# A change to a kernel

A Trainium2 kernel in Tile. Each change is traced through the code before it is run; then its result is given, and at the end why.

## The inputs

From the reference program:

~~~python
D_MODEL = 1024
BATCH = 1
SEQ = 256
DEPTH = 2
CHUNK = 64
Q_BLOCK = 128
N_A_LAYERS = DEPTH // 2
N_B_LAYERS = DEPTH - N_A_LAYERS
D_FF = 2816
D_RNN = D_MODEL
N_LRU_BLOCKS = 8
LRU_BLOCK = D_RNN // N_LRU_BLOCKS
CONV_WIDTH = 4
LRU_C = 8.0
N_HEADS = 8
HEAD_DIM = D_MODEL // (2 * N_HEADS)
ROPE_THETA = 10000.0
EPS = 1e-6
SUBLN_EPS = 1e-5
kernel_name = "hybrid_rglru_diffattn_yoco_macaron"
~~~

The reference program's inputs, by name, type and shape:

~~~text
x: float32 [1, 256, 1024]
ffn1_norm: float32 [2, 1024]
ffn1_w_gate: float32 [2, 1024, 2816]
ffn1_w_up: float32 [2, 1024, 2816]
ffn1_w_down: float32 [2, 2816, 1024]
ffn2_norm: float32 [2, 1024]
ffn2_w_gate: float32 [2, 1024, 2816]
ffn2_w_up: float32 [2, 1024, 2816]
ffn2_w_down: float32 [2, 2816, 1024]
mix_norm: float32 [2, 1024]
rec_w_in: float32 [1, 1024, 2048]
rec_conv_w: float32 [1, 4, 1024]
rec_conv_b: float32 [1, 1024]
rec_w_a: float32 [1, 8, 128, 128]
rec_b_a: float32 [1, 1024]
rec_w_x: float32 [1, 8, 128, 128]
rec_b_x: float32 [1, 1024]
rec_lambda: float32 [1, 1024]
rec_w_out: float32 [1, 1024, 1024]
kv_norm: float32 [1024]
w_k: float32 [1024, 1024]
w_v: float32 [1024, 1024]
k_norm: float32 [64]
lambda_k1: float32 [64]
lambda_k2: float32 [64]
attn_w_q: float32 [1, 1024, 1024]
q_norm: float32 [1, 64]
lambda_q1: float32 [1, 64]
lambda_q2: float32 [1, 64]
sub_norm: float32 [1, 128]
attn_w_o: float32 [1, 1024, 1024]
~~~

## The kernel

This version passes the check below.

~~~python
import math
from contextlib import ExitStack
import numpy as np
import concourse.bass as bass
import concourse.bacc as bacc
import concourse.tile as tile
from concourse import mybir
from concourse.bass_utils import run_bass_kernel_spmd
from concourse._compat import with_exitstack
F32 = mybir.dt.float32
F32R = mybir.dt.float32r
BF16 = mybir.dt.bfloat16
AF = mybir.ActivationFunctionType
ALU = mybir.AluOpType
AX = mybir.AxisListType
P = 128
D = 1024
KD = 8
T = 256
NT = 2
FF = 2816
NF = 22
NH = 8
HD = 64
EPS = 1e-6
SUBLN_EPS = 1e-5
FG = 2
REC_STEPS = (
    "W R0s W R1s R2s R3s R4m L0a L1a R5s R6m W L2s L3s R7s G0m D0 L4m L5m L6m L7a G1s E0 E1 G2m E2 "
    "G3s M0 E3 D1 H4a M1 M2 E4 M3 H6m O0 M4 E5 M5 W W O1 E6 M6 E7 O2 O3 M7"
).split()
ATT_STEPS = (
    "Q0mm K0ss K1mm S0mm S1mm Q1ss V0mm A0 S2ms S3ms A2 V1sm S4mm S5mm O0 A4 O1 O2 A6 O3 O4 O5"
).split()
REC_OUT = "0m 1m 23m 45m 67s"
ATT_OUT = "0m 1m 23m 45m 67s"
TABLE = {AF.Silu: "silu", AF.Sigmoid: "sigmoid", AF.Exp: "exp", AF.Tanh: "exp", AF.Sqrt: "sqrt",
         AF.Gelu_apprx_tanh: "gelu"}
LAMBDA_INIT = 0.8 - 0.6 * math.exp(-0.3 * 1)
V_F1 = (0, 8)
V_F2 = (16, 24)
V_MIX = (32, 40)
V_KV = 48
V_CW = 56
V_CB = 88
V_BA = 96
V_BX = 104
V_SUB = 112
V_LAM = 113
NV = 121
R_COS = 384
R_SIN = 512
NR = 640
RW = 2048
GW = 1024
RB = 3
GB = 6
DA = 1
SA = 2
DM = (8, 8, 8, 7)
MB = 4
SB = 2
AB = 2
B_GU = NF * KD * 2
B_DN = NF * KD
B_FFN = B_GU + B_DN
O_FFN0 = 0
O_AX = O_FFN0 + B_FFN
O_REC = O_AX + 16
O_FFN1 = O_REC + 192
O_FFN2 = O_FFN1 + B_FFN
O_QKV = O_FFN2 + B_FFN
O_FFN3 = O_QKV + 256
NBLK = O_FFN3 + B_FFN
NRAW = NBLK // 16
O_FFN = (O_FFN0, O_FFN1, O_FFN2, O_FFN3)
def offsets(steps, o):
    at = {}
    for step in steps:
        size = {"R": KD, "G": KD, "P": 2 * KD, "H": 2 * KD, "O": KD, "Q": 4 * KD, "K": 4 * KD, "V": 4 * KD}.get(step[0], 0)
        if size:
            at[step[:2]] = o
            o += size
    at["end"] = o
    return at
@with_exitstack
def trunk(ctx: ExitStack, tc, xT, wts, vec, rows, eye, out):
    nc = tc.nc
    const = ctx.enter_context(tc.tile_pool(name="const", bufs=1))
    act = ctx.enter_context(tc.tile_pool(name="act", bufs=1))
    wk = ctx.enter_context(tc.tile_pool(name="wk", bufs=2))
    raws = ctx.enter_context(tc.tile_pool(name="raws", bufs=RB))
    wsp = ctx.enter_context(tc.tile_pool(name="wsp", bufs=GB))
    psm = ctx.enter_context(tc.tile_pool(name="psm", bufs=MB, space=bass.MemoryType.PSUM))
    psa = ctx.enter_context(tc.tile_pool(name="psa", bufs=AB, space=bass.MemoryType.PSUM))
    xa = const.tile([P, KD + KD * T], F32, name="xa")
    x = [xa[:, KD + k * T:KD + (k + 1) * T] for k in range(KD)]
    vt = const.tile([P, NV], F32, name="vt")
    rw = const.tile([P, NR], F32, name="rw")
    ident = const.tile([P, P], F32, name="ident")
    ones = const.tile([P, P], F32, name="ones")
    mhalf = const.tile([P, 16], F32, name="mhalf")
    ebase = const.tile([P, 8], F32, name="ebase")
    granules = {}
    raw_tiles = {}
    load = {}
    def fetch(r):
        raw_tiles[r] = raw = raws.tile([P, RW], F32, name="raw")
        if r < 2:
            for q in range(2):
                h = q * GW + GW // 2
                first = r == 0 and q == 0
                if first:
                    nc.sync.dma_start(out=raw[:, 0:h], in_=wts[r][:, 0:h])
                c = slice(KD * (not first) + (4 * r + 2 * q) * T, KD + (4 * r + 2 * q + 2) * T)
                nc.sync.dma_start(out=xa[:, c], in_=xT[:, c])
                c = slice(h if first else q * GW, (q + 1) * GW)
                nc.sync.dma_start(out=raw[:, c], in_=wts[r][:, c])
        else:
            load["last"] = nc.sync.dma_start(out=raw, in_=wts[r])
    def split(g, run=lambda fn, **kw: fn(**kw)):
        r, gidx = g // 2, g % 2
        if r not in raw_tiles:
            fetch(r)
        raw = raw_tiles[r]
        if r == O_AX // 16:
            if gidx == 0:
                load["ax"] = act.tile([P, 2, RW], F32R, name="xk")
            hi = load["ax"][:, 0, gidx * GW:(gidx + 1) * GW]
            lo = load["ax"][:, 1, gidx * GW:(gidx + 1) * GW]
        else:
            hi = wsp.tile([P, GW], F32R, name="whi")
            lo = wsp.tile([P, GW], F32R, name="wlo")
        n = 2 if g == 0 else 1
        w = GW // n
        for q in range(n):
            a = raw[:, gidx * GW + q * w:gidx * GW + (q + 1) * w]
            c = slice(q * w, (q + 1) * w)
            run(nc.scalar.copy, out=hi[:, c], in_=a)
            nc.vector.tensor_tensor(out=lo[:, c], in0=a, in1=hi[:, c].bitcast(F32), op=ALU.subtract)
        granules[g] = (hi, lo)
    def wblk(b, n=1):
        for r in range(b // 16, min(b // 16 + 1 + DA, NRAW)):
            if r not in raw_tiles:
                fetch(r)
        for g in range(b // 8, min(b // 8 + 1 + SA, 2 * NRAW, 2 * (b // 16 + 1 + DA))):
            if g not in granules:
                split(g)
        hi, lo = granules[b // 8]
        c = slice((b % 8) * P, (b % 8 + n) * P)
        return hi[:, c], lo[:, c]
    def mm2(ps, b, xs, start, stop):
        wh, wl = wblk(b)
        nc.tensor.matmul(out=ps, lhsT=wh, rhs=xs, start=start, stop=False)
        nc.tensor.matmul(out=ps[:, 0, :], lhsT=wl, rhs=xs[:, 0, :], start=False, stop=stop)
    def mm3(ps, b, xs, start, stop):
        wh, wl = wblk(b)
        nc.tensor.matmul(out=ps, lhsT=wh, rhs=xs[:, 0, :], start=start, stop=False)
        nc.tensor.matmul(out=ps, lhsT=wh, rhs=xs[:, 1, :], start=False, stop=False)
        return nc.tensor.matmul(out=ps, lhsT=wl, rhs=xs[:, 0, :], start=False, stop=stop)
    def tail(ps, scale=1.0):
        b = w1()
        nc.scalar.activation(b, ps[:, 1, :], AF.Copy, scale=scale)
        return b
    def head_plus_tail(dst, ps):
        b = tail(ps)
        nc.vector.tensor_tensor(out=dst, in0=ps[:, 0, :], in1=b, op=ALU.add)
    def bank(shape, tag="m"):
        if tag == "a":
            return psa.tile(shape, F32, name="aux")
        if tag == "s":
            return psm.tile(shape, F32, name="sc", bufs=SB)
        return psm.tile(shape, F32, name="mm")
    def split_scaled(dst, src, gain):
        nc.scalar.activation(dst[:, 0, :], src, AF.Copy, scale=gain)
        nc.vector.scalar_tensor_tensor(out=dst[:, 1, :], in0=src, scalar=gain, in1=dst[:, 0, :].bitcast(F32),
                                       op0=ALU.mult, op1=ALU.subtract)
    def split_plain(dst, src):
        nc.scalar.copy(out=dst[:, 0, :], in_=src)
        nc.vector.tensor_tensor(out=dst[:, 1, :], in0=src, in1=dst[:, 0, :].bitcast(F32), op=ALU.subtract)
    last = {}
    def follow(fn, *args, **kw):
        if "act" in last:
            with tc.issue_after(last["act"].ins):
                last["act"] = fn(*args, **kw)
        else:
            last["act"] = fn(*args, **kw)
    def lut(out, in_, func, **kw):
        name = TABLE[func]
        if last.get("table") != name:
            last["table"] = name
            follow(nc.scalar.preload_act_table, func)
        follow(nc.scalar.activation, out, in_, func, **kw)
    acc_state = {}
    def sumsq(k, pool=False):
        if k == 0:
            acc = wk.tile([P, T], F32, name="acc", bufs=1)
            acc_state["t"] = acc
            nc.scalar.activation(acc, x[0], AF.Square)
        else:
            sq = w1()
            nc.scalar.activation(sq, x[k], AF.Square)
            eng = nc.gpsimd if pool else nc.vector
            eng.tensor_tensor(out=acc_state["t"], in0=acc_state["t"], in1=sq, op=ALU.add)
    def rstd(name, bcast=True):
        acc = acc_state["t"]
        ps = psa.tile([P, 512], F32, name="aux")
        for t in range(NT):
            nc.tensor.matmul(out=ps[:, t:t + 1], lhsT=acc[:, t * P:(t + 1) * P], rhs=ones[:, 0:1],
                             start=True, stop=True)
        v = wk.tile([P, NT], F32, name="rv")
        nc.vector.tensor_scalar(v, ps[:, 0:NT], 1.0 / D, EPS, op0=ALU.mult, op1=ALU.add)
        rt = const.tile([P, NT], F32, name=f"rt_{name}")
        nc.gpsimd.tensor_tensor(out=rt, in0=v, in1=mhalf[:, 0:NT], op=ALU.pow)
        if not bcast:
            return rt, None
        diag = w1()
        for t in range(NT):
            nc.vector.tensor_scalar(diag[:, t * P:(t + 1) * P], ident, rt[:, t:t + 1], None, op0=ALU.mult)
        pb = psa.tile([P, 512], F32, name="aux")
        nc.tensor.matmul(out=pb[:, 0:T], lhsT=ones, rhs=diag, start=True, stop=True)
        rb = wk.tile([P, T], F32, name="rb")
        nc.scalar.copy(out=rb, in_=pb[:, 0:T])
        return rt, rb
    def new_xs(pre="xs"):
        if pre == "xk":
            t = act.tile([P, KD, 2, T], F32R, name="xk")
            return [t[:, k] for k in range(KD)]
        return [act.tile([P, 2, T], F32R, name=f"{pre}{k}") for k in range(KD)]
    def slot(i, shape, dt):
        return act.tile(shape, dt, name=f"b{i}")
    def w1(shape=(P, T), dt=F32):
        return wk.tile(list(shape), dt, name="w1", bufs=10)
    def w2(shape, dt=F32):
        return wk.tile(list(shape), dt, name="w2", bufs=6)
    xs = new_xs()
    nc.vector.memset(ones, 1.0)
    nc.gpsimd.memset(mhalf, -0.5)
    nc.gpsimd.memset(ebase, math.e)
    follow(nc.scalar.preload_act_table, AF.Silu)
    last["table"] = "silu"
    warm = ones.bitcast(BF16)
    pw = psa.tile([P, 2 * P], F32, name="aux")
    for i in range(18):
        nc.tensor.matmul(out=pw, lhsT=warm[:, 0:P], rhs=warm, start=True, stop=True)
    wblk(0)
    wblk(16)
    nc.sync.dma_start(out=ident, in_=eye)
    nc.sync.dma_start(out=vt[:, 0:V_LAM], in_=vec[:, 0:V_LAM])
    for k in range(KD):
        split_scaled(xs[k], x[k], xa[:, k:k + 1])
    for k in range(KD):
        sumsq(k)
    def ffn(i, xs, rb_fn, after, hook=None):
        rb = None
        hs = []
        o = O_FFN[i]
        pair = {}
        def finish(f, ps):
            t12 = w2([P, 2, T])
            for j in range(2):
                head_plus_tail(t12[:, j, :], ps[j])
            nc.vector.tensor_tensor(out=t12, in0=t12, in1=rb.unsqueeze(1).broadcast_to([P, 2, T]), op=ALU.mult)
            s = w1()
            lut(s, t12[:, 0, :], AF.Silu)
            h = w1()
            nc.vector.tensor_tensor(out=h, in0=s, in1=t12[:, 1, :], op=ALU.mult)
            if f % 2 == 0:
                pair["t"] = slot(f // 2, [P, 2, 2, T], F32R)
            split_plain(pair["t"][:, f % 2], h)
            hs.append(pair["t"][:, f % 2])
        pss = {}
        for f in range(NF):
            pss[f] = ps = [bank([P, 2, T], "mms"[f % 3]) for _ in range(2)]
            if f < FG:
                if f == FG - 1:
                    for k in range(KD):
                        for ff in range(FG):
                            for j in range(2):
                                mm2(pss[ff][j], o + k * 2 * FG + ff * 2 + j, xs[k], k == 0, k == KD - 1)
            else:
                for k in range(KD):
                    for j in range(2):
                        mm2(ps[j], o + f * 16 + k * 2 + j, xs[k], k == 0, k == KD - 1)
            if f < FG - 1:
                continue
            if f == FG - 1:
                _, rb = rb_fn()
                for ff in range(FG):
                    finish(ff, pss.pop(ff))
            else:
                finish(f, pss.pop(f))
            if hook and f == 5:
                hook()
        o += B_GU
        for d in range(KD):
            if d < DM[i]:
                ps = psm.tile([P, 2, T], F32, name="mm")
                for f in range(NF):
                    mm2(ps, o + d * NF + f, hs[f], f == 0, f == NF - 1)
                b = tail(ps, 0.5)
                nc.vector.scalar_tensor_tensor(out=x[d], in0=ps[:, 0, :], scalar=0.5, in1=x[d],
                                               op0=ALU.mult, op1=ALU.add)
                nc.vector.tensor_tensor(out=x[d], in0=x[d], in1=b, op=ALU.add)
            else:
                ps = psm.tile([P, T], F32, name="mm")
                for f in range(NF):
                    mm3(ps, o + d * NF + f, hs[f], f == 0, f == NF - 1)
                nc.vector.scalar_tensor_tensor(out=x[d], in0=ps, scalar=0.5, in1=x[d], op0=ALU.mult, op1=ALU.add)
            after(d)
            if i == 0 and d == 4:
                wblk(O_AX)
    def out_proj(at, ins, plan):
        groups = [[int(d) for d in g[:-1]] for g in plan.split()]
        n = sum(step[0] == "O" for step in at)
        ps = {}
        def first(k):
            if not ps:
                for g, p in zip(groups, plan.split()):
                    t = bank([P, len(g), T], p[-1])
                    for q, d in enumerate(g):
                        ps[d] = t[:, q, :]
            for d in range(KD):
                mm3(ps[d], at["O%d" % k] + d, ins[k], k == 0 and any(d == g[0] for g in groups), False)
        def second(after):
            for g in groups:
                for d in g:
                    for k in range(n, KD):
                        mm3(ps[d], at["end"] + d * (KD - n) + k - n, ins[k], False, k == KD - 1 and d == g[-1])
                for d in g:
                    nc.vector.tensor_tensor(out=x[d], in0=ps[d], in1=x[d], op=ALU.add)
                    after(d)
        return first, second
    def prep(xs_new, voff, pool=False):
        def f(d):
            split_scaled(xs_new[d], x[d], vt[:, voff + d:voff + d + 1])
            sumsq(d, pool)
        return f
    sp = const.tile([P, KD], F32, name="sp")
    nsp8 = const.tile([P, KD], F32, name="nsp8")
    sp4 = const.tile([P, KD], F32, name="sp4")
    lamt = const.tile([P, 1], F32, name="lamt")
    nlam = const.tile([P, 1], F32, name="nlam")
    gcos = [const.tile([P, NT, HD], F32, name=f"gc{qi}") for qi in range(2)]
    gsin = [const.tile([P, NT, HD], F32, name=f"gs{qi}") for qi in range(2)]
    rt_ = rw[:, 0:6 * HD].rearrange("p (a d) -> p a d", d=HD)
    def small():
        with tc.issue_after(load["last"].ins):
            nc.sync.dma_start(out=vt[:, V_LAM:NV], in_=vec[:, V_LAM:NV])
            nc.sync.dma_start(out=rw, in_=rows)
        s1 = wk.tile([P, KD], F32, name="s1")
        s2 = wk.tile([P, KD], F32, name="s2")
        s3 = wk.tile([P, KD], F32, name="s3")
        lamv = vt[:, V_LAM:V_LAM + KD]
        nc.vector.tensor_scalar(s1, lamv, -1.0, None, op0=ALU.mult)
        nc.vector.tensor_tensor(out=s2, in0=s1, in1=lamv, op=ALU.min)
        nc.gpsimd.tensor_tensor(out=s3, in0=ebase, in1=s2, op=ALU.pow)
        nc.vector.tensor_scalar(s2, s3, 2.0, None, op0=ALU.add)
        nc.vector.reciprocal(s2, s2)
        nc.vector.tensor_tensor(out=s3, in0=s3, in1=s2, op=ALU.mult)
        nc.vector.tensor_tensor(out=s2, in0=s3, in1=s3, op=ALU.mult)
        nc.vector.tensor_scalar(sp, s2, 1.0 / 17.0, 1.0 / 15.0, op0=ALU.mult, op1=ALU.add)
        for n in (13, 11, 9, 7, 5, 3, 1):
            nc.vector.tensor_tensor(out=sp, in0=sp, in1=s2, op=ALU.mult)
            nc.vector.tensor_scalar(sp, sp, 1.0 / n, None, op0=ALU.add)
        nc.vector.scalar_tensor_tensor(out=sp, in0=sp, scalar=2.0, in1=s3, op0=ALU.mult, op1=ALU.mult)
        nc.vector.scalar_tensor_tensor(out=sp, in0=s1, scalar=0.0, in1=sp, op0=ALU.max, op1=ALU.add)
        nc.vector.tensor_scalar(nsp8, sp, -8.0, None, op0=ALU.mult)
        nc.vector.tensor_scalar(sp4, sp, 4.0, None, op0=ALU.mult)
        lp = wk.tile([P, 2, HD], F32, name="lp")
        nc.vector.tensor_tensor(out=lp, in0=rt_[:, 2:4, :], in1=rt_[:, 4:6, :], op=ALU.mult)
        ls = wk.tile([P, 2], F32, name="ls")
        nc.vector.reduce_sum(ls, lp, axis=AX.X)
        nc.gpsimd.tensor_tensor(out=ls, in0=ebase[:, 0:2], in1=ls, op=ALU.pow)
        nc.vector.tensor_tensor(out=lamt, in0=ls[:, 0:1], in1=ls[:, 1:2], op=ALU.subtract)
        nc.vector.tensor_scalar(nlam, lamt, -1.0, -LAMBDA_INIT, op0=ALU.mult, op1=ALU.add)
        for qi in range(2):
            gc, gs = gcos[qi], gsin[qi]
            for t in range(NT):
                cs = rw[:, R_COS + t * HD:R_COS + (t + 1) * HD]
                sn = rw[:, R_SIN + t * HD:R_SIN + (t + 1) * HD]
                nc.gpsimd.tensor_tensor(out=gc[:, t, :], in0=cs, in1=rt_[:, qi, :], op=ALU.mult)
                nc.gpsimd.tensor_tensor(out=gs[:, t, 0:32], in0=sn[:, 0:32], in1=rt_[:, qi, 32:64], op=ALU.mult)
                nc.gpsimd.tensor_tensor(out=gs[:, t, 32:64], in0=sn[:, 32:64], in1=rt_[:, qi, 0:32], op=ALU.mult)
                if qi == 0:
                    nc.gpsimd.tensor_scalar(gc[:, t, :], gc[:, t, :], HD ** -0.5, None, op0=ALU.mult)
                    nc.gpsimd.tensor_scalar(gs[:, t, :], gs[:, t, :], HD ** -0.5, None, op0=ALU.mult)
    xs_mix = new_xs()
    ffn(0, xs, lambda: rstd("f10"), prep(xs_mix, V_MIX[0]), small)
    def recurrent(xs, rb_fn, after):
        rb = None
        pend = {}
        zr = [slot(4 + g, [P, 4, T], F32) for g in range(2)]
        ix = [slot(6 + g, [P, 4, T], F32) for g in range(2)]
        rbuf = [act.tile([P, 2, 3 + T], F32, name=f"rbuf{i}") for i in range(2)]
        for i in range(2):
            nc.vector.memset(rbuf[i][:, :, 0:3], 0.0)
        def proj(b, tag, n, dst):
            nonlocal rb
            ps = bank([P, n, T], tag)
            for q in range(n):
                for k in range(KD):
                    last["pe"] = mm3(ps[:, q, :], b + q * KD + k, xs[k], k == 0 and q == 0,
                                     k == KD - 1 and q == n - 1)
            if rb is None:
                _, rb = rb_fn()
            nc.vector.tensor_tensor(out=dst, in0=ps, in1=rb.unsqueeze(1).broadcast_to([P, n, T]), op=ALU.mult)
        def conv(j, b, tag, n):
            rp = rbuf[j // n % 2]
            proj(b, tag, n, rp[:, 0:n, 3:3 + T])
            for q in range(n):
                taps(j + q, rp[:, q, :])
        def taps(j, rp):
            xcj = w1()
            for q in range(4):
                w = vt[:, V_CW + q * KD + j:V_CW + q * KD + j + 1]
                if q == 0:
                    nc.scalar.activation(xcj, rp[:, 0:T], AF.Identity, scale=w, bias=vt[:, V_CB + j:V_CB + j + 1])
                else:
                    nc.vector.scalar_tensor_tensor(out=xcj, in0=rp[:, q:q + T], scalar=w, in1=xcj,
                                                   op0=ALU.mult, op1=ALU.add)
            xcs = w2([P, 2, T], F32R)
            split_plain(xcs, xcj)
            pend[j] = (xcj, xcs)
        def lru(j, tag):
            g, jj = j // 4, j % 4
            xcj, xcs = pend.pop(j)
            pg = bank([P, 2, T], tag)
            with tc.issue_after(last["pe"].ins):
                for u in range(2):
                    mm3(pg[:, u, :], O_AX + u * KD + j, xcs, u == 0, u == 1)
            lut(zr[g][:, jj, :], pg[:, 0, :], AF.Sigmoid, bias=vt[:, V_BA + j:V_BA + j + 1])
            i = w1()
            lut(i, pg[:, 1, :], AF.Sigmoid, bias=vt[:, V_BX + j:V_BX + j + 1])
            nc.vector.tensor_tensor(out=ix[g][:, jj, :], in0=i, in1=xcj, op=ALU.mult)
        def decay(g):
            av = slot(8 + g, [P, 4, T], F32)
            for q in range(4):
                j = 4 * g + q
                z = zr[g][:, q, :]
                lut(av[:, q, :], z, AF.Exp, scale=nsp8[:, j:j + 1])
                lut(z, z, AF.Tanh, scale=sp4[:, j:j + 1])
                nc.vector.scalar_tensor_tensor(out=ix[g][:, q, :], in0=av[:, q, :], scalar=1.0, in1=ix[g][:, q, :],
                                               op0=ALU.add, op1=ALU.mult)
            lut(zr[g], zr[g], AF.Sqrt)
            for q in range(4):
                h = ix[g][:, q, :]
                nc.vector.tensor_tensor(out=h, in0=h, in1=zr[g][:, q, :], op=ALU.mult)
                nc.vector.tensor_tensor_scan(h, av[:, q, :], h, 0.0, op0=ALU.mult, op1=ALU.add)
        gs = []
        pair = {}
        def gate(j, b, tag, n):
            proj(b, tag, n, gel[j // 4][:, j % 4:j % 4 + n, :])
        def gelu(j):
            t = gel[j // 4][:, j % 4, :]
            lut(t, t, AF.Gelu_apprx_tanh)
        def merge(j):
            h = ix[j // 4][:, j % 4, :]
            nc.vector.tensor_tensor(out=h, in0=h, in1=gel[j // 4][:, j % 4, :], op=ALU.mult)
            if j % 2 == 0:
                pair["t"] = slot(j // 2, [P, 2, 2, T], F32R)
            hi, lo = pair["t"][:, j % 2, 0, :], pair["t"][:, j % 2, 1, :]
            nc.vector.tensor_copy(hi, h)
            nc.vector.tensor_tensor(out=lo, in0=h, in1=hi.bitcast(F32), op=ALU.subtract)
            gs.append(pair["t"][:, j % 2])
        gel = [slot(10, [P, 4, T], F32), slot(11, [P, 4, T], F32)]
        at = offsets(REC_STEPS, O_REC)
        first, second = out_proj(at, gs, REC_OUT)
        for step in REC_STEPS:
            kind = step[0]
            if kind == "W":
                split(max(granules) + 1, follow)
                continue
            j = int(step[1])
            if kind in "RP":
                conv(j, at[step[:2]], step[2], "RP".index(kind) + 1)
            elif kind in "GH":
                gate(j, at[step[:2]], step[2], "GH".index(kind) + 1)
            elif kind == "L":
                lru(j, step[2])
            else:
                {"D": decay, "M": merge, "E": gelu, "O": first}[kind](j)
        second(after)
    xs_f20 = new_xs()
    recurrent(xs_mix, lambda: rstd("mix0"), prep(xs_f20, V_F2[0]))
    xs_f11 = new_xs()
    xkv = new_xs("xk")
    pr1 = prep(xs_f11, V_F1[1])
    def after_l0(d):
        pr1(d)
        split_scaled(xkv[d], x[d], vt[:, V_KV + d:V_KV + d + 1])
    ffn(1, xs_f20, lambda: rstd("f20"), after_l0)
    kvrt = {}
    def rs_l1():
        rt, rb = rstd("l1")
        kvrt["t"] = rt
        return rt, rb
    xs_q = new_xs()
    ffn(2, xs_f11, rs_l1, prep(xs_q, V_MIX[1]))
    def attention(xs, rt_q, rt_kv, after):
        qkT = {}
        for i, nm in enumerate(("q", "k")):
            for n in range(2):
                qkT[nm, n] = slot(6 + 2 * i + n, [P, 4, T], F32)
        vv = []
        for t in range(NT):
            vt_ = slot(4 + t, [P, 2, 512], F32)
            vv.append([vt_[:, 0], vt_[:, 1]])
        facq = [wk.tile([P, NT, 8], F32, name=f"facq{n}", bufs=1) for n in range(2)]
        def qk_post(nm, ps, rt, t, n):
            qi = 0 if nm == "q" else 1
            sq = w2([P, 8, HD])
            nc.scalar.activation(sq, ps, AF.Square, scale=rt[:, t:t + 1])
            ss = wk.tile([P, 8], F32, name="ss")
            nc.vector.reduce_sum(ss, sq, axis=AX.X)
            nc.vector.tensor_scalar(ss, ss, 1.0 / HD, EPS, op0=ALU.mult, op1=ALU.add)
            if nm == "q":
                fac = facq[n][:, t, :]
            else:
                fac = wk.tile([P, 8], F32, name="fac")
            nc.gpsimd.tensor_tensor(out=fac, in0=ss, in1=mhalf[:, 0:8], op=ALU.pow)
            nc.vector.tensor_scalar(fac, fac, rt[:, t:t + 1], None, op0=ALU.mult)
            tn = w2([P, 8, HD])
            if nm == "q":
                nc.scalar.copy(out=tn, in_=ps.rearrange("p (g d) -> p g d", d=HD))
            else:
                nc.vector.tensor_tensor(out=tn, in0=ps.rearrange("p (g d) -> p g d", d=HD),
                                        in1=fac.unsqueeze(2).broadcast_to([P, 8, HD]), op=ALU.mult)
            rr = w2([P, 8, HD])
            gs, gc = gsin[qi], gcos[qi]
            nc.gpsimd.tensor_tensor(out=rr[:, :, 0:32], in0=tn[:, :, 32:64],
                                    in1=gs[:, t, 0:32].unsqueeze(1).broadcast_to([P, 8, 32]), op=ALU.mult)
            nc.gpsimd.tensor_tensor(out=rr[:, :, 32:64], in0=tn[:, :, 0:32],
                                    in1=gs[:, t, 32:64].unsqueeze(1).broadcast_to([P, 8, 32]), op=ALU.mult)
            nc.vector.tensor_tensor(out=tn, in0=tn, in1=gc[:, t, :].unsqueeze(1).broadcast_to([P, 8, HD]),
                                    op=ALU.mult)
            nc.vector.tensor_tensor(out=tn, in0=tn, in1=rr, op=ALU.add)
            pt = psa.tile([P, 512], F32, name="aux")
            for hh in range(4):
                nc.tensor.transpose(pt[:, hh * P:(hh + 1) * P], tn[:, 2 * hh:2 * hh + 2, :], ident)
            nc.scalar.copy(out=qkT[nm, n][:, :, t * P:(t + 1) * P], in_=pt.rearrange("p (h q) -> p h q", q=P))
        def proj(nm, o, src, rt, n, tags):
            pst = [bank([P, 512], tags[t]) for t in range(NT)]
            for k in range(KD):
                hi, lo = wblk(o + k * 4, 4)
                for t in range(NT):
                    xh = src[k][:, 0, t * P:(t + 1) * P]
                    xl = src[k][:, 1, t * P:(t + 1) * P]
                    nc.tensor.matmul(out=pst[t], lhsT=xh, rhs=hi, start=k == 0, stop=False)
                    nc.tensor.matmul(out=pst[t], lhsT=xh, rhs=lo, start=False, stop=False)
                    nc.tensor.matmul(out=pst[t], lhsT=xl, rhs=hi, start=False, stop=k == KD - 1)
            r = rt() if callable(rt) else rt
            for t in range(NT):
                if nm == "v":
                    nc.scalar.activation(vv[t][n], pst[t], AF.Copy, scale=r[:, t:t + 1])
                else:
                    qk_post(nm, pst[t], r, t, n)
        rq = {}
        def rtq():
            if "t" not in rq:
                rq["t"] = rt_q()[0]
            return rq["t"]
        pT = {}
        r0 = {}
        ats = []
        def softmax(t, h0, nh, tags):
            nk = P * (t + 1)
            n, j = h0 // 4, h0 % 4
            pc = [bank([P, nh, nk], tags[c]) for c in range(2)]
            qs = qkT["q", n][:, j:j + nh]
            ks = qkT["k", n][:, j:j + nh]
            for hh in range(nh):
                for c in range(2):
                    cs = slice(c * HD, (c + 1) * HD)
                    nc.tensor.matmul(out=pc[c][:, hh, :], lhsT=qs[cs, hh, t * P:(t + 1) * P],
                                     rhs=ks[cs, hh, 0:nk], start=True, stop=True)
            fq = facq[n].rearrange("p t (h c) -> p t h c", c=2)[:, t, j:j + nh, :]
            mx = wk.tile([P, 2, 4], F32, name="mx")
            sm = wk.tile([P, 2, 4], F32, name="sm")
            pr = []
            for c in range(2):
                nc.vector.memset(pc[c][0:HD, :, nk - HD:nk], -1.0e30)
                nc.vector.reduce_max(mx[:, c, 0:nh], pc[c], axis=AX.X, negate=True)
                nc.vector.tensor_tensor(out=mx[:, c, 0:nh], in0=mx[:, c, 0:nh], in1=fq[:, :, c], op=ALU.mult)
                p = w2([P, nh, nk])
                pr.append(p)
                for i in range(nh):
                    lut(p[:, i, :], pc[c][:, i, :], AF.Exp, bias=mx[:, c, i:i + 1],
                                         scale=fq[:, i, c:c + 1], accum_out=sm[:, c, i:i + 1])
            ra = wk.tile([P, 2, 4], F32, name="ra", bufs=4)
            nc.vector.reciprocal(ra[:, :, 0:nh], sm[:, :, 0:nh])
            for i in range(nh):
                r0[t, h0 + i] = ra[:, 0, i:i + 1]
            rm = wk.tile([P, 4], F32, name="rm")
            nc.vector.scalar_tensor_tensor(out=rm[:, 0:nh], in0=ra[:, 1, 0:nh], scalar=nlam[:, 0:1], in1=sm[:, 0, 0:nh],
                                           op0=ALU.mult, op1=ALU.mult)
            pt = psa.tile([P, nh, nk], F32, name="aux")
            for i in range(nh):
                nc.vector.scalar_tensor_tensor(out=pr[0][:, i, :], in0=pr[1][:, i, :], scalar=rm[:, i:i + 1],
                                               in1=pr[0][:, i, :], op0=ALU.mult, op1=ALU.add)
                for b in range(t + 1):
                    nc.tensor.transpose(pt[:, i, b * P:(b + 1) * P], pr[0][:, i, b * P:(b + 1) * P], ident)
            if len(ats) % 2 == 0:
                ats.append(slot(10 if len(ats) % 4 == 0 else 11, [P, 2, 512], F32))
            else:
                ats.append(ats[-1])
            at = ats[-1][:, (len(ats) - 1) % 2, :].rearrange("p (h q) -> p h q", h=nh)
            nc.scalar.copy(out=at, in_=pt)
            for i in range(nh):
                pT[t, h0 + i] = at[:, i, :]
        os_ = []
        opair = []
        for i in range(4):
            pair = slot(i, [P, 2, 2, T], F32R)
            opair.append(pair)
            os_ += [pair[:, 0], pair[:, 1]]
        def av(h0):
            po = psa.tile([P, 4, P], F32, name="aux")
            for i in range(2):
                h = h0 + i
                for t in range(NT):
                    for b in range(t + 1):
                        nc.tensor.matmul(out=po[:, 2 * i + t, :], lhsT=pT[t, h][:, b * P:(b + 1) * P],
                                         rhs=vv[b][h // 4][:, (h % 4) * P:(h % 4 + 1) * P],
                                         start=b == 0, stop=b == t)
            ss = wk.tile([P, 4], F32, name="oss")
            rr = wk.tile([P, 4], F32, name="orr")
            o = w2((P, 4, P))
            for i in range(4):
                r = r0[i % 2, h0 + i // 2]
                nc.scalar.activation(o[:, i, :], po[:, i, :], AF.Square, scale=r, accum_out=ss[:, i:i + 1])
                nc.vector.tensor_scalar(rr[:, i:i + 1], r, 1.0 - LAMBDA_INIT, None, op0=ALU.mult)
            nc.vector.tensor_scalar(ss, ss, 1.0 / P, SUBLN_EPS, op0=ALU.mult, op1=ALU.add)
            fr = wk.tile([P, 4], F32, name="ofr")
            nc.gpsimd.tensor_tensor(out=fr, in0=ss, in1=mhalf[:, 0:4], op=ALU.pow)
            nc.vector.tensor_tensor(out=fr, in0=fr, in1=rr, op=ALU.mult)
            for i in range(4):
                nc.scalar.activation(o[:, i, :], po[:, i, :], AF.Copy, scale=fr[:, i:i + 1])
            pt = psa.tile([P, 2, T], F32, name="aux")
            for i in range(4):
                nc.tensor.transpose(pt[:, i // 2, (i % 2) * P:(i % 2 + 1) * P], o[:, i, :], ident)
            pair = opair[h0 // 2]
            g = vt[:, V_SUB:V_SUB + 1]
            nc.scalar.activation(pair[:, :, 0, :], pt, AF.Copy, scale=g)
            nc.vector.scalar_tensor_tensor(out=pair[:, :, 1, :], in0=pt, scalar=g, in1=pair[:, :, 0, :].bitcast(F32),
                                           op0=ALU.mult, op1=ALU.subtract)
        at = offsets(ATT_STEPS, O_QKV)
        first, second = out_proj(at, os_, ATT_OUT)
        for step in ATT_STEPS:
            kind, a = step[0], int(step[1])
            if kind == "Q":
                proj("q", at[step[:2]], xs, rtq, a, step[2:])
            elif kind in "KV":
                proj(kind.lower(), at[step[:2]], xkv, rt_kv, a, step[2:])
            elif kind == "S":
                softmax(0 if a % 3 == 0 else 1, 4 * (a // 3) + (0, 0, 2)[a % 3], 4 if a % 3 == 0 else 2, step[2:])
            else:
                {"A": av, "O": first}[kind](a)
        second(after)
    xs_f21 = new_xs()
    attention(xs_q, lambda: rstd("mix1", bcast=False), kvrt["t"], prep(xs_f21, V_F2[1], True))
    def store(d):
        nc.sync.dma_start(out=out[:, d * T:(d + 1) * T], in_=x[d])
    ffn(3, xs_f21, lambda: rstd("f21"), store)
def kernel(**inp):
    g = {k: np.asarray(v) for k, v in inp.items()}
    f = np.float32
    def seq(a):
        return [a.reshape(-1, P, P)]
    def blocks(w, n0=0, n1=None):
        a = w.reshape(w.shape[0] // P, P, w.shape[1] // P, P).transpose(2, 0, 1, 3)
        return a[n0:n1]
    def ffn_blocks(l, n):
        gate = blocks(g[f"{n}_w_gate"][l])
        up = blocks(g[f"{n}_w_up"][l])
        a = np.stack([gate, up], axis=2)
        first = a[:FG].transpose(1, 0, 2, 3, 4)
        return seq(first) + seq(a[FG:]) + seq(blocks(g[f"{n}_w_down"][l]))
    def halves(w):
        return w.reshape(KD, P, 2, 4, P).transpose(2, 0, 3, 1, 4).reshape(2, 32, P, P)
    def mixer(steps, parts, w_out):
        last = blocks(w_out)
        a, n = [], 0
        for step in steps:
            if step[0] in parts:
                a += seq(parts[step[0]][int(step[1])])
            elif step[0] == "O":
                a += seq(last[:, int(step[1])])
                n += 1
        return a + seq(last[:, n:])
    order = ffn_blocks(0, "ffn1")
    order += seq(g["rec_w_a"][0]) + seq(g["rec_w_x"][0])
    w_in = blocks(g["rec_w_in"][0])
    rec = {"R": w_in[KD:], "G": w_in[:KD]}
    rec["P"] = [rec["R"][j:j + 2] for j in range(KD)]
    rec["H"] = [rec["G"][j:j + 2] for j in range(KD)]
    order += mixer(REC_STEPS, rec, g["rec_w_out"][0])
    order += ffn_blocks(0, "ffn2")
    order += ffn_blocks(1, "ffn1")
    order += mixer(ATT_STEPS, {"Q": halves(g["attn_w_q"][0]), "K": halves(g["w_k"]), "V": halves(g["w_v"])},
                   g["attn_w_o"][0])
    order += ffn_blocks(1, "ffn2")
    wts = np.concatenate(order, axis=0).reshape(NRAW, 16, P, P).transpose(0, 2, 1, 3).reshape(NRAW, P, RW)
    def cols(v):
        return np.asarray(v).reshape(-1, P).T
    vec = np.concatenate(
        [cols(g["ffn1_norm"][0]), cols(g["ffn1_norm"][1]), cols(g["ffn2_norm"][0]), cols(g["ffn2_norm"][1]),
         cols(g["mix_norm"][0]), cols(g["mix_norm"][1]), cols(g["kv_norm"])]
        + [cols(g["rec_conv_w"][0, q]) for q in range(4)]
        + [cols(g["rec_conv_b"][0]), cols(g["rec_b_a"][0]), cols(g["rec_b_x"][0]), cols(g["sub_norm"][0]),
           cols(g["rec_lambda"][0])], axis=1)
    rows = np.broadcast_to(
        np.stack([g["q_norm"][0], g["k_norm"], g["lambda_q1"][0], g["lambda_q2"][0],
                  g["lambda_k1"], g["lambda_k2"]])[None], (P, 6, HD))
    inv = (10000.0 ** (-np.arange(0, HD, 2) / float(HD))).astype(f)
    ang = np.arange(T, dtype=f)[:, None] * inv[None, :]
    ang = np.concatenate([ang, ang], axis=1)
    sgn = np.concatenate([-np.ones(HD // 2, f), np.ones(HD // 2, f)])
    cos = np.cos(ang).astype(f)
    sin = (np.sin(ang) * sgn).astype(f)
    def toks(a):
        return a.reshape(NT, P, HD).transpose(1, 0, 2).reshape(P, NT * HD)
    rows = np.concatenate([rows.reshape(P, 6 * HD), toks(cos), toks(sin)], axis=1)
    arrays = {
        "xT": np.concatenate([cols(g["ffn1_norm"][0]),
                              g["x"][0].T.reshape(KD, P, T).transpose(1, 0, 2).reshape(P, KD * T)], axis=1),
        "wts": wts,
        "vec": vec,
        "rows": rows,
        "eye": np.eye(P, dtype=f),
    }
    arrays = {k: np.ascontiguousarray(v) for k, v in arrays.items()}
    nc = bacc.Bacc("TRN2", target_bir_lowering=False, num_devices=1)
    args = [nc.dram_tensor(k, v.shape, mybir.dt.from_np(v.dtype), kind="ExternalInput").ap()
            for k, v in arrays.items()]
    out = nc.dram_tensor("outT", (P, KD * T), F32, kind="ExternalOutput").ap()
    with tile.TileContext(nc, schedule_with_timeline_sim=True) as tc:
        trunk(tc, *args, out)
    r = run_bass_kernel_spmd(nc, [arrays], core_ids=[0])
    o = np.asarray(r.results[0]["outT"])
    return np.ascontiguousarray(o.reshape(P, KD, T).transpose(2, 1, 0).reshape(1, T, D))
~~~

## The check

Each version is built for the chip and then run in the instruction-level simulator with its race detector on. The run must end, and the outputs must be finite and agree with the reference within bounds. A version can fail by a data race, a semaphore race, a deadlock, NaN or inf, wrong values, a read of memory that it has not written, or a refusal by the build. The simulator fills memory that was never written with NaN and refuses most reads of bytes that still belong to an earlier tile. Tile gives a tile its slot at its first write; tiles of one tag take their slots in the order in which the code first writes them, while other ready work may be reordered; a deadlock over slots is found when the kernel is built.

## Change 1, to the kernel above

~~~diff
--- before.py
+++ after.py
@@ -74,6 +74,258 @@
 NBLK = O_FFN3 + B_FFN
 NRAW = NBLK // 16
 O_FFN = (O_FFN0, O_FFN1, O_FFN2, O_FFN3)
+START = {"tensor": 1040, "scalar": 720, "vector": 820, "gpsimd": 720, "sync": 720}
+HOP = 94
+HOLD = 60
+class Op:
+    __slots__ = ("i", "eng", "fn", "a", "k", "pitch", "lat", "deps", "outs", "users", "new", "n", "start", "fin", "tail", "port")
+def is_ap(v):
+    return hasattr(v, "tensor") and hasattr(v, "ap")
+def width(v):
+    n = 1
+    for _, c in v.ap[1:]:
+        n *= c
+    return n
+def region(v):
+    size = mybir.dt.size(v.dtype)
+    row = v.ap[0][0]
+    lo = v.offset % row if row else v.offset
+    hi = lo + sum(s * (c - 1) for s, c in v.ap[1:]) + 1
+    if v.space == bass.MemoryType.PSUM:
+        return 0, 1 << 20
+    return lo * size, hi * size
+def cost(op):
+    k, out = op.k, op.outs[0] if op.outs else None
+    ins = [v for v in list(op.a) + list(k.values()) if is_ap(v) and not any(v is o for o in op.outs)]
+    psum = [v for v in ins if v.space == bass.MemoryType.PSUM]
+    n = width(out) if out is not None else 1
+    if op.eng == "tensor":
+        if op.fn == "transpose":
+            return 109, 220
+        m = width(k["rhs"])
+        if k["rhs"].dtype == BF16:
+            return m / 2.4 + 3, m / 2.4 + 175
+        if k["rhs"].dtype == F32R:
+            return 0.4508 * m + 2.6, 0.4508 * m + 165
+        p = 4 * m / 2.4 + 3 if m > 8 else 222
+        if k["lhsT"].ap[0][1] <= HD:
+            p /= 2
+        return p, p + 170
+    if op.eng == "scalar":
+        if op.fn == "preload_act_table":
+            return 1294, 1283
+        scaled = is_ap(k.get("scale")) or is_ap(k.get("bias"))
+        p = n / 1.2 + ((65 + 20 * scaled) if psum else (100 + 85 * scaled))
+        lat = n / 1.2 + (172 if psum else 195 + 90 * scaled)
+        return (p + 93, lat + 200) if len(op.outs) > 1 else (p, lat)
+    if op.eng == "vector":
+        if op.fn in ("reduce_sum", "reduce_max"):
+            n = width(ins[0])
+        if op.fn == "tensor_copy":
+            return n / 1.92 + 67, n / 1.92 + 155
+        if op.fn == "memset":
+            return n / 0.96 + 10, n / 0.96 + 50
+        if op.fn == "tensor_tensor_scan":
+            return n * 2 / 0.96 + 55, n * 2 / 0.96 + 140
+        rate = 0.96
+        if op.fn == "tensor_scalar" and not psum:
+            rate = 1.92
+        scalar = op.fn in ("tensor_scalar", "scalar_tensor_tensor") and len(ins) > (1 if op.fn == "tensor_scalar" else 2)
+        return n / rate + (125 if scalar else 68), n / rate + (210 if scalar else 153)
+    if op.eng == "gpsimd":
+        if op.fn == "memset":
+            return 30, 100
+        if k.get("op") == ALU.pow:
+            return 300 + 170 * n, 340 + 170 * n
+        return 120 + 2.14 * n, 160 + 2.14 * n
+    return 420, 0
+class Recorder:
+    def __init__(self, nc):
+        self.nc = nc
+        self.ops = []
+        self.hist = {}
+        self.tiles = {}
+        self.seen = {}
+        self.last = {}
+        self.key = None
+        for name in START:
+            setattr(self, name, Queue(self, name))
+    def depend(self, op, j):
+        if j is not None and j != op.i:
+            op.deps.add(j)
+    def add(self, eng, fn, a, k):
+        op = Op()
+        op.i, op.eng, op.fn, op.a, op.k = len(self.ops), eng, fn, a, k
+        op.deps, op.users, op.new = set(), [], []
+        op.outs = [v for v in ([k["out"]] if "out" in k else list(a[:1])) + [k.get("accum_out")] if is_ap(v)]
+        ins = [v for v in list(a) + list(k.values()) if is_ap(v) and not any(v is o for o in op.outs)]
+        op.pitch, op.lat = cost(op)
+        op.port = False
+        if eng in ("vector", "gpsimd"):
+            big = [v for v in ins if v.space != bass.MemoryType.PSUM and width(v) > 1]
+            one = fn in ("tensor_scalar", "tensor_copy")
+            op.port = len(big) >= (1 if one else 2) and k.get("op") != ALU.pow and fn != "memset"
+        for v, w in [(v, False) for v in ins] + [(v, True) for v in op.outs]:
+            if v.space == bass.MemoryType.DRAM:
+                continue
+            name = v.tensor.name
+            lo, hi = region(v)
+            if name not in self.hist:
+                self.hist[name] = []
+                t = v.tensor
+                self.tiles[name] = dict(tag=t.tag, bufs=t.tag_meta.bufs, acc=set(), k=self.seen.setdefault(t.tag, 0))
+                self.seen[t.tag] += 1
+                op.new.append(name)
+            for j, l, h, ww in self.hist[name]:
+                if (w or ww) and l < hi and lo < h:
+                    self.depend(op, j)
+            if w:
+                self.hist[name] = [x for x in self.hist[name] if not (lo <= x[1] and x[2] <= hi)]
+            self.hist[name].append((op.i, lo, hi, w))
+            self.tiles[name]["acc"].add(op.i)
+        for key in [eng] * (eng in ("tensor", "sync")) + [self.key] * (self.key is not None):
+            self.depend(op, self.last.get(key))
+            self.last[key] = op.i
+        self.ops.append(op)
+        return op
+    def tails(self):
+        ops = self.ops
+        extra = {}
+        by = {}
+        for name, t in self.tiles.items():
+            by.setdefault(t["tag"], []).append(t)
+        for ts in by.values():
+            for a, b in zip(ts, ts[ts[0]["bufs"]:]):
+                first = min(b["acc"])
+                for j in a["acc"]:
+                    if j < first:
+                        extra.setdefault(first, set()).add(j)
+        for op in ops:
+            op.tail = 0
+            op.n = len(op.deps)
+            for j in op.deps:
+                ops[j].users.append(op.i)
+        for op in reversed(ops):
+            op.tail += op.pitch
+            for j in op.deps | extra.get(op.i, set()):
+                p = ops[j]
+                w = 0 if p.eng == op.eng else p.lat + HOP - p.pitch + (4000 if p.eng == "sync" else 0)
+                p.tail = max(p.tail, op.tail + w)
+    def plan(self):
+        ops = self.ops
+        self.tails()
+        left = {n: len(t["acc"]) for n, t in self.tiles.items()}
+        free = {}
+        unplaced = {}
+        for n, t in self.tiles.items():
+            free.setdefault(t["tag"], [0] * t["bufs"])
+            unplaced.setdefault(t["tag"], set()).add(t["k"])
+        now = dict(START)
+        ready = {e: [] for e in START}
+        pe = [op.i for op in ops if op.eng == "tensor"]
+        at = 0
+        dma = port = 0
+        done = [False] * len(ops)
+        rdy = {}
+        def when(op):
+            r = 0
+            for j in op.deps:
+                p = ops[j]
+                r = max(r, p.start + p.pitch if p.eng == op.eng else p.fin + HOP)
+            return r
+        def slots(op):
+            r = 0
+            for n in op.new:
+                t = self.tiles[n]
+                f = free[t["tag"]]
+                ahead = sum(1 for q in unplaced[t["tag"]] if q < t["k"])
+                if len(f) <= ahead:
+                    return None
+                r = max(r, f[ahead] + HOP if f[ahead] else 0)
+            return r
+        for op in ops:
+            if not op.n:
+                ready[op.eng].append(op.i)
+                rdy[op.i] = 0
+        order = []
+        while len(order) < len(ops):
+            best = None
+            total = now["tensor"] + (ops[pe[at]].tail if at < len(pe) else 0)
+            soon = []
+            t = now["tensor"]
+            for p in pe[at:at + 14]:
+                t += ops[p].pitch
+                for u in ops[p].users:
+                    c = ops[u]
+                    if c.eng != "tensor" and all(j == p or done[j] for j in c.deps):
+                        soon.append((t - ops[p].pitch + ops[p].lat + HOP, c))
+            for e in START:
+                cand = []
+                for i in ready[e]:
+                    op = ops[i]
+                    s = slots(op) if op.new else 0
+                    if s is None:
+                        continue
+                    s = max(now[e], rdy[i], s)
+                    if op.port:
+                        s = max(s, port)
+                    cand.append((s, op))
+                if not cand:
+                    continue
+                first = min(s for s, _ in cand)
+                s, op = max(((s, c) for s, c in cand if s <= first + HOLD), key=lambda x: x[1].tail)
+                held = False
+                if e in ("vector", "scalar"):
+                    for r, c in cand + [x for x in soon if x[1].eng == e]:
+                        if s < r < s + op.pitch and c.tail > op.tail and total - c.tail < s + op.pitch:
+                            held = True
+                best = min(best, (held, s, e, op.i)) if best else (held, s, e, op.i)
+            _, s, e, i = best
+            op = ops[i]
+            op.start, op.fin = s, s + op.lat
+            if e == "sync":
+                v = op.k["out"]
+                rows = v.ap[0][1]
+                nb = width(v) * 4
+                begin = max(s + 1100 + (800 if s < 1000 else 0), dma)
+                dma = begin + rows / 16 * (nb / 25.6 + 2)
+                op.fin = dma + 1050
+            if op.port:
+                port = max(port, s + (op.lat if e == "gpsimd" else op.pitch))
+            now[e] = s + op.pitch
+            for n in op.new:
+                t = self.tiles[n]
+                ahead = sum(1 for q in unplaced[t["tag"]] if q < t["k"])
+                free[t["tag"]].pop(ahead)
+                unplaced[t["tag"]].discard(t["k"])
+            ready[e].remove(i)
+            done[i] = True
+            order.append(op)
+            if e == "tensor":
+                at += 1
+            for u in op.users:
+                c = ops[u]
+                c.n -= 1
+                if not c.n:
+                    ready[c.eng].append(u)
+                    rdy[u] = when(c)
+            for n in {v.tensor.name for v in list(op.a) + list(op.k.values()) if is_ap(v) and v.space != bass.MemoryType.DRAM}:
+                left[n] -= 1
+                if not left[n]:
+                    t = self.tiles[n]
+                    free[t["tag"]].append(max(ops[j].fin for j in t["acc"]))
+                    free[t["tag"]].sort()
+        return order
+    def emit(self, tc):
+        order = self.plan()
+        with tc.manual_schedule():
+            for op in order:
+                getattr(getattr(self.nc, op.eng), op.fn)(*op.a, **op.k)
+class Queue:
+    def __init__(self, rec, name):
+        self.rec, self.name = rec, name
+    def __getattr__(self, fn):
+        return lambda *a, **k: self.rec.add(self.name, fn, a, k)
 def offsets(steps, o):
     at = {}
     for step in steps:
@@ -85,7 +337,7 @@
     return at
 @with_exitstack
 def trunk(ctx: ExitStack, tc, xT, wts, vec, rows, eye, out):
-    nc = tc.nc
+    nc = Recorder(tc.nc)
     const = ctx.enter_context(tc.tile_pool(name="const", bufs=1))
     act = ctx.enter_context(tc.tile_pool(name="act", bufs=1))
     wk = ctx.enter_context(tc.tile_pool(name="wk", bufs=2))
@@ -118,7 +370,7 @@
                 nc.sync.dma_start(out=raw[:, c], in_=wts[r][:, c])
         else:
             load["last"] = nc.sync.dma_start(out=raw, in_=wts[r])
-    def split(g, run=lambda fn, **kw: fn(**kw)):
+    def split(g):
         r, gidx = g // 2, g % 2
         if r not in raw_tiles:
             fetch(r)
@@ -136,7 +388,7 @@
         for q in range(n):
             a = raw[:, gidx * GW + q * w:gidx * GW + (q + 1) * w]
             c = slice(q * w, (q + 1) * w)
-            run(nc.scalar.copy, out=hi[:, c], in_=a)
+            nc.scalar.copy(out=hi[:, c], in_=a)
             nc.vector.tensor_tensor(out=lo[:, c], in0=a, in1=hi[:, c].bitcast(F32), op=ALU.subtract)
         granules[g] = (hi, lo)
     def wblk(b, n=1):
@@ -179,18 +431,13 @@
         nc.scalar.copy(out=dst[:, 0, :], in_=src)
         nc.vector.tensor_tensor(out=dst[:, 1, :], in0=src, in1=dst[:, 0, :].bitcast(F32), op=ALU.subtract)
     last = {}
-    def follow(fn, *args, **kw):
-        if "act" in last:
-            with tc.issue_after(last["act"].ins):
-                last["act"] = fn(*args, **kw)
-        else:
-            last["act"] = fn(*args, **kw)
     def lut(out, in_, func, **kw):
-        name = TABLE[func]
-        if last.get("table") != name:
-            last["table"] = name
-            follow(nc.scalar.preload_act_table, func)
-        follow(nc.scalar.activation, out, in_, func, **kw)
+        nc.key = "lut"
+        if last.get("table") != TABLE[func]:
+            last["table"] = TABLE[func]
+            nc.scalar.preload_act_table(func)
+        nc.scalar.activation(out, in_, func, **kw)
+        nc.key = None
     acc_state = {}
     def sumsq(k, pool=False):
         if k == 0:
@@ -237,7 +484,9 @@
     nc.vector.memset(ones, 1.0)
     nc.gpsimd.memset(mhalf, -0.5)
     nc.gpsimd.memset(ebase, math.e)
-    follow(nc.scalar.preload_act_table, AF.Silu)
+    nc.key = "lut"
+    nc.scalar.preload_act_table(AF.Silu)
+    nc.key = None
     last["table"] = "silu"
     warm = ones.bitcast(BF16)
     pw = psa.tile([P, 2 * P], F32, name="aux")
@@ -345,9 +594,8 @@
     gsin = [const.tile([P, NT, HD], F32, name=f"gs{qi}") for qi in range(2)]
     rt_ = rw[:, 0:6 * HD].rearrange("p (a d) -> p a d", d=HD)
     def small():
-        with tc.issue_after(load["last"].ins):
-            nc.sync.dma_start(out=vt[:, V_LAM:NV], in_=vec[:, V_LAM:NV])
-            nc.sync.dma_start(out=rw, in_=rows)
+        nc.sync.dma_start(out=vt[:, V_LAM:NV], in_=vec[:, V_LAM:NV])
+        nc.sync.dma_start(out=rw, in_=rows)
         s1 = wk.tile([P, KD], F32, name="s1")
         s2 = wk.tile([P, KD], F32, name="s2")
         s3 = wk.tile([P, KD], F32, name="s3")
@@ -400,7 +648,7 @@
             ps = bank([P, n, T], tag)
             for q in range(n):
                 for k in range(KD):
-                    last["pe"] = mm3(ps[:, q, :], b + q * KD + k, xs[k], k == 0 and q == 0,
+                    mm3(ps[:, q, :], b + q * KD + k, xs[k], k == 0 and q == 0,
                                      k == KD - 1 and q == n - 1)
             if rb is None:
                 _, rb = rb_fn()
@@ -426,9 +674,8 @@
             g, jj = j // 4, j % 4
             xcj, xcs = pend.pop(j)
             pg = bank([P, 2, T], tag)
-            with tc.issue_after(last["pe"].ins):
-                for u in range(2):
-                    mm3(pg[:, u, :], O_AX + u * KD + j, xcs, u == 0, u == 1)
+            for u in range(2):
+                mm3(pg[:, u, :], O_AX + u * KD + j, xcs, u == 0, u == 1)
             lut(zr[g][:, jj, :], pg[:, 0, :], AF.Sigmoid, bias=vt[:, V_BA + j:V_BA + j + 1])
             i = w1()
             lut(i, pg[:, 1, :], AF.Sigmoid, bias=vt[:, V_BX + j:V_BX + j + 1])
@@ -469,7 +716,7 @@
         for step in REC_STEPS:
             kind = step[0]
             if kind == "W":
-                split(max(granules) + 1, follow)
+                split(max(granules) + 1)
                 continue
             j = int(step[1])
             if kind in "RP":
@@ -662,6 +909,7 @@
     def store(d):
         nc.sync.dma_start(out=out[:, d * T:(d + 1) * T], in_=x[d])
     ffn(3, xs_f21, lambda: rstd("f21"), store)
+    nc.emit(tc)
 def kernel(**inp):
     g = {k: np.asarray(v) for k, v in inp.items()}
     f = np.float32
~~~

### Trace

1. Hunks in order.
 - `START`, `Op`, `region`, `cost`, `Recorder`, `Queue`: each engine call is recorded, planned on a timing model, then replayed under `tc.manual_schedule()`.
 - `nc = Recorder(tc.nc)`: every call in `trunk` now records. Pools, tags, shapes, `bufs` and operands are unchanged.
 - `split`: `run` is gone and a plain `nc.scalar.copy` remains.
 - `follow` is removed; `lut` sets `nc.key = "lut"` around the table preload and activation. The first preload does the same.
 - `small`: two DMAs lose `issue_after(load["last"].ins)`.
 - `proj` and `lru` in `recurrent`: `last["pe"]` and its `issue_after` go. The "W" step calls `split(...)` without `follow`.
 - `nc.emit(tc)` is the last line of `trunk`.

2. Leftover names. `follow` appeared in `lut`, the Silu preload and the "W" step, and all three are edited. `last["pe"]` was written in `proj` and read in `lru`; both are gone. `load["last"]` now holds an `Op`, and no line reads `.ins` from it. No dangling read is left.

3. Operand recovery. `op.outs` takes `k["out"]`, or else `a[:1]`, plus `accum_out`. For `nc.vector.reduce_sum(ls, lp, axis=AX.X)` it is `ls`; for `transpose(pt[...], tn[...], ident)` it is `pt`; for `tensor_tensor_scan(h, av, h, 0.0, ...)` it is `h`, whose second appearance is the same object and is covered by the write record. For `preload_act_table(func)` the first argument is no AP, so outs is empty and `cost` returns at the preload line. `bias`, `scale`, `scalar`, `in1` and positional scalars all lie in `a` or `k`, so they enter `ins`. Every matmul passes `rhs=` and `lhsT=` by keyword, so `cost` finds them.

4. Can replay put a reader before its writer? `add` compares each access with `self.hist[name]` and adds an edge if `w or ww` and the ranges overlap. `region` gives bytes in the partition row, ignoring partitions, which only adds edges. `warm` is `ones` as BF16: 256 elements of 2 bytes, the same 512 bytes that the fp32 memset covers. A PSUM tile is always the whole range.
 Pruning drops entries lying inside a new write, but that write has just taken edges to them, so a later access reaches them transitively. For `memset(pc[c][0:HD, ...])` the matmul entries are dropped, yet `reduce_max` depends on the memset, which depends on the matmuls. A strided write whose bounding range spans gaps also took edges over that range. Order survives.

5. Does the replay rely on these edges for hardware waits? No: `getattr(getattr(self.nc, op.eng), op.fn)(*op.a, **op.k)` issues through the real object inside the Tile context, so waits are derived again from the actual accesses. The time model's errors cost time, not order. The planned list is a topological order of the recorded edges, because an op enters `ready` only when `c.n` reaches 0.

6. PSUM accumulation. In `proj`, only `k == 0 and q == 0` starts the bank, and later q groups rely on the bits it cleared. The Trainium skill's page on PSUM says that `first_mm` clears the bank's bits over the written quadrants and that a write with a clear bit overwrites. Matmul order is therefore vital. `for key in [eng] * (eng in ("tensor", "sync"))` chains every tensor op to the one before, so PE order is exactly program order, in `out_proj`'s shared banks as well. `lru` needed `issue_after` against reordering only; the chain subsumes it.

7. Activation tables. Could a Sigmoid run while the exp table is active? Every `lut` call and every preload sets the key and chains through `self.last["lut"]`, so their mutual order is program order: Exp and Tanh under "exp", then the Sqrt preload, then Sqrt. Copies, Square and Identity float between them. The Trainium skill's ScalarE page says cheap functions such as copy and identity appear in every set as filler. `square` is not named there, but it was never tied to `follow` in the earlier code either; that point rests on no printed line changed here.

8. Slots. Could the plan reach `best` equal to None, or a slot deadlock? `slots` demands `len(f) > ahead`, where `ahead` counts unplaced earlier tiles of the tag. A later tile can take a slot only if one remains for each earlier unplaced tile. Take the earliest unscheduled op in recorded order: its deps are all earlier and done, its `ahead` is 0, and it needs one free slot. So the question becomes whether the recorded order alone fits the `bufs`.

9. Counts in recorded order.
 - `mm`, 4: FFN f=0 and f=1 hold two each, total 4; both are finished before f=3 asks again (`"mms"[2]` is "s", 2 slots).
 - `out_proj` in the recurrent part: four m tiles and one s tile at O0, which follows H6m, the last projection. In attention O0 follows S5mm; `av` then uses `aux` only.
 - `aux`, 2: in `av`, `po` and `pt`; in `rstd`, `ps` then `pb`. Fits.
 - `whi`/`wlo`, 6: `wblk` keeps g to g+2; `wblk(16)` at the start makes granules 0 to 4, five. "W W" raises the lead to at most four, giving four live, since O0's granule is used up by then.
 - `raw`, 3: at d=4 of FFN 0 the last block is 352+109=461, row 28, granule 57. Granules to 59 are split, so rows 28 and 29 are spent. `wblk(O_AX)` fetches 33 and 34; 33 is fully split, 34 half. Rows 30 and 31 then fit beside 34, one after the other: two.
 - `b10`, 1: S0 and S1 fill it, S2 and S3 use `b11`, A0 and A2 read `b10`, then S4 takes it again. A2 stands before S4.
 - `ra`, 4: S0 to S3 before A2. Fits.

10. Freed slots. `left[n]` counts distinct accessing ops per tile, and `acc` is a set of the same ops, so it reaches zero exactly after the last one is emitted. A reuse is emitted only then, so a slot wait never names a later instruction. The first recorded touch of every tile is a write, matching when the slot is assigned.

11. DMAs. `small` lost its dependency, but "sync" is chained, so both loads stay behind the weight load recorded last. Readers of `vt` and `rw` have history edges to them. Stores read `x[d]` after its final adds.

12. Plan mechanics. `best` compares `(bool, float, str, int)`, and `held` only ranks candidates, so it cannot starve the last one. The pools stay open because `emit` runs inside `trunk`. What is left out: `tc.manual_schedule`, `t.tag`, `t.tag_meta` and the handle of a bitcast view are not printed, so no verdict rests on guesses about them.

13. Weighing. No fault followed. The riskiest new access is a reordered first write into a recycled slot such as `whi`; `if len(f) <= ahead: return None`, with `left` counting, closes it. The forecast is a pass, with the residual risk in the unseen manual scheduling.

Verdict before the run: it passes the check (chance of passing: 80 in 100).

### Result

The version deadlocked.

~~~text
DeadlockException: Deadlock detected!
Tile raw_1613 (needed by I-8101, InstDMACopy from kernel.py::323) is waiting for a slot of tag 'raw' (without tag= or offset=, a tile's tag is its name) of pool 'raws' (bufs=3); all of that tag's slots are held by raw_1586, raw_1597, raw_1608.
Tile orr_1602 (needed by I-8034, InstTensorScalarPtr from kernel.py::323) is waiting for a slot of tag 'orr' (without tag= or offset=, a tile's tag is its name) of pool 'wk' (bufs=2); all of that tag's slots are held by orr_1546, orr_1591.
If the tiles on a line above must be live at the same time, raise bufs= for their tag or give some of them another tag.
  line 985, in kernel: with tile.TileContext(nc, schedule_with_timeline_sim=True) as tc:
~~~

## Trying a fix

I-8034, an `InstTensorScalarPtr`, needs a slot for `orr_1602` while both are held by `orr_1546` and `orr_1591`. By the tile numbers these are the `rr` tiles of A6, A2 and A4. `av` fills `rr` with four column writes. `add` puts the name in `op.new` of the first recorded write only, and the columns are disjoint, so the others get no edge to it. `slots` holds back column 0; column 2, which reads S3's `ra`, passes untested, likely before A2's last read of `orr_1546`. The vector queue then stalls, and the splits that would free raws 1586, 1597 and 1608 for `raw_1613` likely sit behind it. Every access must follow the tile's first recorded one. An edge in `add` also covers `oss`, `mx`, `sm`, `t12` and the pair tiles.

~~~diff
--- before.py
+++ after.py
@@ -177,4 +177,5 @@
                 self.seen[t.tag] += 1
                 op.new.append(name)
+            self.depend(op, min(self.tiles[name]["acc"], default=op.i))
             for j, l, h, ww in self.hist[name]:
                 if (w or ww) and l < hi and lo < h:
~~~

The op that carries `new` is now planned before every other access to its tile, so the slot test guards the real first write. The edge always points to an earlier op, so no cycle arises, and the earliest unscheduled op still finds its reserved slot. `default=op.i` adds nothing for a new tile. The plan shifts, which could show a second fault in the unprinted manual scheduling; a pass is likely. Chance of passing: 88 in 100.

The patched version passed the check.

The pass bears out the cause: tying each access to the tile's first recorded one cures the fault for the check; the patched version was not run on a chip. Which column was emitted early stays unshown. "Every access must follow" is too strong: testing and charging the slot at whichever access the plan places first would also meet the rule. The edge adds more order than needed, giving up planning a disjoint write ahead of the first even with a slot free.

## Why change 1 failed

The deciding rule is the check's: Tile gives a tile its slot at its first write. Under the replay that means first in emitted order, whereas `s = slots(op) if op.new else 0` tests the access recorded first. Before the change the same disjoint writes were ordered by Tile's own scheduler, which allotted the slots as it ordered them, so no separate plan could disagree with it.

On a chip. The build stops while the instructions are being ordered, so no program exists and nothing reaches a chip.

The trace in hindsight. Step 10 failed: "A reuse is emitted only then" and "The first recorded touch of every tile is a write, matching when the slot is assigned". It assumed that the first recorded access is also the first emitted. Step 8 applied `slots` as if it guarded every opening write, though the candidate line calls it only `if op.new`. Its argument that the recorded order fits shows that the model can advance, not that Tile's slots follow the model. Step 13 repeated the error: it held that `if len(f) <= ahead: return None` closes the risk of a reordered first write, but that test is not reached for a first write that was not the first recorded.

Asking which tiles have disjoint opening writes would have reached `orr`, which step 9 does not count. Step 4's edges hold, but disjoint writes get none; the patched version passes with each access tied to its tile's first recorded one. Step 12 left the manual scheduling unseen, and the fault needs it: the emitted order held on each engine, together with the stated first-write rule.

To carry over. When a change replaces Tile's ordering with a planned one, check that the access at which a slot is tested and charged is the one emitted first, either by charging whichever comes first or by ordering the others after the charged one, and try it on a tile of few `bufs` filled by several disjoint, independent writes.
